# A change to a kernel

A Trainium2 kernel in raw Bass for eight cores. Each change is traced through the code before it is run; then its result is given, and at the end why.

## The inputs

From the reference program:

~~~python
D_MODEL = 1024
BATCH = 8
SEQ = 2048
DEPTH = 1
N_ATTN_HEADS = 8
HEAD_DIM = 64
D_ATTN = N_ATTN_HEADS * HEAD_DIM
D_POOL = D_MODEL - D_ATTN
POOL_WINDOWS = (2, 4, 8, 16)
N_POOL_GROUPS = len(POOL_WINDOWS)
POOL_GROUP_DIM = D_POOL // N_POOL_GROUPS
D_MIX = D_ATTN + D_POOL
D_IN_PROJ = 3 * D_ATTN + D_POOL
MOBA_BLOCK = 256
MOBA_TOPK = 3
Q_CHUNK = 128
ROPE_THETA = 10000.0
D_FF = ((8 * D_MODEL // 3 + 127) // 128) * 128
CONV_WIDTH = 3
RMS_EPS = 1e-6
NEG_INF = -1e30
kernel_name = "hybrid_moba_pool_convffn_layer"
def setup_inputs(seed: int = 0) -> dict:
    key = jax.random.key(seed)
    ks = jax.random.split(key, 16)
    f32 = jnp.float32
    def nrm(k, shape, scale):
        return jax.random.normal(k, shape, f32) * scale
    return {
        "x": nrm(ks[0], (BATCH, SEQ, D_MODEL), 1.0),
        "norm_mix_pre": 1.0 + nrm(ks[1], (DEPTH, D_MODEL), 0.05),
        "w_in": nrm(ks[2], (DEPTH, D_MODEL, D_IN_PROJ), D_MODEL ** -0.5),
        "w_pool": nrm(ks[3], (DEPTH, N_POOL_GROUPS, POOL_GROUP_DIM, POOL_GROUP_DIM), POOL_GROUP_DIM ** -0.5),
        "b_pool": nrm(ks[4], (DEPTH, D_POOL), 0.01),
        "pool_scale": 1.0 + nrm(ks[5], (DEPTH, D_POOL), 0.1),
        "w_out": nrm(ks[6], (DEPTH, D_MIX, D_MODEL), D_MIX ** -0.5),
        "norm_mix_post": 1.0 + nrm(ks[7], (DEPTH, D_MODEL), 0.05),
        "norm_ffn_pre": 1.0 + nrm(ks[8], (DEPTH, D_MODEL), 0.05),
        "w_up": nrm(ks[9], (DEPTH, D_MODEL, 2 * D_FF), D_MODEL ** -0.5),
        "conv_w": nrm(ks[10], (DEPTH, CONV_WIDTH, 1, 2 * D_FF), CONV_WIDTH ** -0.5),
        "conv_b": nrm(ks[11], (DEPTH, 2 * D_FF), 0.01),
        "w_down": nrm(ks[12], (DEPTH, D_FF, D_MODEL), D_FF ** -0.5),
        "norm_ffn_post": 1.0 + nrm(ks[13], (DEPTH, D_MODEL), 0.05),
    }
~~~

## The kernel

This version passes the check below. Parts that the changes do not touch are left out, as marked.

~~~python
import heapq
import numpy as np
from contextlib import ExitStack
import concourse.bass as bass
import concourse.mybir as mybir
from concourse.bass_utils import run_bass_kernel_spmd
from concourse.alu_op_type import AluOpType as ALU
F32 = mybir.dt.float32
BF16 = mybir.dt.bfloat16
AF = mybir.ActivationFunctionType
AX = mybir.AxisListType
S = 2048
D = 1024
NT = 16
NG = 4
H = 8
DH = 64
DFF = 2816
NPAIR = 22
NEG = -30000.0
EPS = 1e-6
SCALE = DH ** -0.5
COMPUTE = ("pe", "act", "dve", "pool")
P_ATT, P_PREP, P_SEC1, P_FFN = 0, 1000000, 2000000, 3000000
class Buf:
    def __init__(self, excl=False):
        self.w = []
        self.r = []
        self.pw = []
        self.excl = excl
    def rd(self):
        return self.w + self.r if self.excl else list(self.w)
    def wr_new(self):
        deps = self.r + self.w
        self.pw = deps
        self.w = []
        self.r = []
        return list(deps)
    def wr_more(self):
        return list(self.pw)
    def all(self):
        return self.r + self.w
class Sched:
    LAT = {("act", "pe"): 0.145, ("dve", "pe"): 0.145, ("pool", "pe"): 0.145, ("pe", "act"): 0.3, ("pe", "dve"): 0.272,
           ("act", "dve"): 0.102, ("act", "pool"): 0.15, ("dve", "act"): 0.093, ("dve", "pool"): 0.143,
           ("pool", "act"): 0.147, ("pool", "dve"): 0.102, ("act", "act"): 0.087, ("dve", "dve"): 0.104,
           ("pool", "pool"): 0.148}
    RATE = 300000.0
    CAST = 230000.0
    def __init__(self, nc, st):
        self.nc = nc
        self.st = st
        self.streams = {e: [] for e in COMPUTE + ("sp",)}
        self.sems = {e: st.enter_context(nc.semaphore("s_" + e)) for e in COMPUTE}
        self.dsem = {}
        self.order = 0
        self.base = 0
    def _collect(self, eng, rd, wr, wp, deps):
        ds = list(deps)
        for b in rd:
            ds += b.rd()
        for b in wr:
            ds += b.wr_new()
        for b in wp:
            ds += b.wr_more()
            if eng == "pe":
                ds += [h for h in b.w if h["eng"] == "pe"]
        return ds
    def _add(self, o, raw, rd, wr, wp, prio=None):
        seen = set()
        o["raw"] = [d for d in raw if id(d) not in seen and not seen.add(id(d))]
        o["idx"] = self.order
        o["prio"] = self.base + self.order if prio is None else prio
        self.order += 1
        self.streams[o["eng"]].append(o)
        for b in rd:
            b.r.append(o)
        for b in list(wr) + list(wp):
            b.w.append(o)
        return o
    @staticmethod
    def cost(eng, n, kind):
        if eng == "pe":
            return max(n, 60) / 2400.0 + 0.0025, n / 2400.0
        if eng == "act":
            occ = 0.051 + n / 1200.0
            if kind == "acc":
# ... lines 88 to 105 left out
        return 0.06, 0.06
    def op(self, eng, fn, rd=(), wr=(), wp=(), deps=(), n=512, kind=None):
        raw = self._collect(eng, rd, wr, wp, deps)
        occ, dur = self.cost(eng, n, kind)
        o = dict(fn=fn, kind="op", sig=False, seq=0, eng=eng, cost=occ, dur=dur)
        return self._add(o, raw, rd, wr, wp)
    def dma(self, queue, key, pairs, rd=(), wr=(), wp=(), deps=(), nbytes=524288, cast=False, prio=None):
        raw = self._collect(queue, rd, wr, wp, deps)
        if key not in self.dsem:
            self.dsem[key] = [self.st.enter_context(self.nc.semaphore("d_" + key)), 0]
        o = dict(kind="dma", key=key, sig=False, seq=0, eng=queue, ndma=len(pairs), nbytes=nbytes, cast=cast,
                 fn=lambda e: [e.dma_start(out=o_, in_=i_) for (o_, i_) in pairs],
                 cost=(0.62 if queue == "pool" else 0.45) * len(pairs))
        return self._add(o, raw, rd, wr, wp, prio)
    def schedule(self):
        ops = [o for s in self.streams.values() for o in s]
# ... lines 122 to 124 left out
        for o in ops:
            for d in o["raw"]:
                users[id(d)].append(o)
            remaining[id(o)] = len(o["raw"])
            ready[id(o)] = 0.0
# ... lines 130 to 138 left out
        for _ in range(len(ops)):
# ... lines 140 to 150 left out
            t, _, e = best
            while wait[e] and wait[e][0][0] <= t + 1e-9:
                c = heapq.heappop(wait[e])
                heapq.heappush(avail[e], c[1:])
# ... lines 155 to 162 left out
            self.est = max(self.est, fin)
            out[e].append(o)
            for u in users[id(o)]:
                if o["kind"] == "dma":
# ... lines 167 to 179 left out
    def emit(self, block):
        self.schedule()
        for e, s in self.streams.items():
            for o in s:
                best = {}
                o["deps"] = []
                for d in o["raw"]:
                    if d["kind"] == "dma":
                        o["deps"].append(d)
                    elif not (d["eng"] == "pe" and e == "pe"):
                        if d["eng"] not in best or best[d["eng"]]["pos"] < d["pos"]:
                            best[d["eng"]] = d
                for d in best.values():
                    d["sig"] = True
                    o["deps"].append(d)
        keyq = {}
        for e, s in self.streams.items():
# ... lines 197 to 228 left out
        block.gpsimd(make("pool"))
        block.scalar(make("act"))
        block.vector(make("dve"))
        block.tensor(make("pe"))
LAST = {}
def build():
    nc = bass.Bass("TRN2", target_bir_lowering=False)
    def din(name, shape):
        return nc.dram_tensor(name, list(shape), F32, kind="ExternalInput").ap()
# ... lines 238 to 254 left out
    out_d = nc.dram_tensor("out", [S, D], F32, kind="ExternalOutput").ap()
    x1_d = nc.dram_tensor("x1s", [S, D], F32, kind="Internal").ap()
    with ExitStack() as st:
        MEM = st.enter_context(nc.sbuf_tensor("MEM", [128, 53184], F32))
        top = [0]
        def carve(n):
            a = top[0]
            top[0] += n
            assert top[0] <= 53184, top[0]
            return a
        def f32v(a, n):
            return MEM[:, a:a + n]
        def b16v(a, n):
            return MEM[:, a:a + n].bitcast(BF16)
        aWIN, aKT, aQT, aVA, aHY = carve(8192), carve(8192), carve(4096), carve(6144), carve(8192)
        aXS, aXN, aRP, aST, aGP, aPL, aPT = carve(4096), carve(1024), carve(4096), carve(1536), carve(1024), carve(2816), carve(2048)
        wqk = [b16v(aWIN + i * 1024, 1024).rearrange("p (c n) -> p c n", c=8) for i in range(4)]
        wvu = [b16v(aWIN + 4096 + i * 2048, 2048).rearrange("p (c n) -> p c n", c=8) for i in range(2)]
# ... lines 273 to 276 left out
        KT = [b16v(aKT + i * 2048, 2048).rearrange("p (h n) -> p h n", h=8) for i in range(4)]
        wst = [f32v(a, 2048).rearrange("p (c n) -> p c n", c=8) for a in (aKT + 2048, aKT + 4096, aKT + 6144, aQT + 2048)]
        QT = [b16v(aQT + i * 2048, 2048).rearrange("p (h n) -> p h n", h=8) for i in range(2)]
        gbuf = [b16v(aQT + i * 512 if i < 4 else (aKT + (i - 4) * 512 if i < 20 else aQT + 2048 + (i - 20) * 512), 512)
                for i in range(NPAIR)]
        VA = b16v(aVA, 6144).rearrange("p (t r n) -> p t r n", t=NT, r=4)
        wd = [b16v(aVA + c * 512 if c < 12 else aWIN + (c - 12) * 512, 512) for c in range(NPAIR)]
        HY = b16v(aHY, 8192).rearrange("p (c n) -> p c n", c=8)
# ... lines 285 to 289 left out
        stg = [[b16v(aST + i * 512 + s * 256, 256) for s in range(2)] for i in range(3)]
        tden = [f32v(aGP + i * 512, 512) for i in range(2)]
        g_fpost = f32v(aGP, 1024)
        poolA = b16v(aPL, 768).rearrange("p (a g n) -> p a g n", a=3, g=4)
        wpool = b16v(aPL + 768, 256).rearrange("p (g n) -> p g n", g=4)
        uring = b16v(aPL + 1024, 1280).rearrange("p (t n) -> p t n", t=5)
        diffs = [b16v(aPL + 2304 + i * 256, 256) for i in range(2)]
        PT = [b16v(aPT + i * 256, 256) for i in range(4)]
# ... lines 298 to 316 left out
        MBT = MEM[0:64, aGM:aGM + 256].bitcast(BF16)
        aT8 = carve(256)
        top8 = f32v(aT8, 256).rearrange("p (a j) -> p a j", j=8)
        MB = b16v(carve(128), 128)
# ... lines 321 to 323 left out
        corr = f32v(aHL + 88, 88).rearrange("p (c k) -> p c k", c=44)
        PS = [st.enter_context(nc.psum_tensor("ps%d" % i, [128, 1024], F32)) for i in range(4)]
        bk = [PS[i // 2][:, (i % 2) * 512:(i % 2) * 512 + 512] for i in range(8)]
        bkh = [b.bitcast(BF16) for b in bk]
        bank = [Buf(excl=True) for _ in range(8)]
        block = st.enter_context(nc.Block())
        sc = Sched(nc, st)
        op, dma = sc.op, sc.dma
        B = {}
        def buf(name):
            if name not in B:
                B[name] = Buf()
            return B[name]
        def W(first, b):
            return dict(wr=[b]) if first else dict(wp=[b])
        sc.base = P_PREP
        dma("act", "c0", [(gcol, gcol_d)], wr=[buf("gcol")], nbytes=4096)
        dma("act", "c1", [(mk, mk_d), (colp, colp_d), (hm, hm_d)], wr=[buf("c1")], nbytes=60000)
        dma("pool", "cst", [(cst, idtri_d)], wr=[buf("cst")], nbytes=131072, cast=True)
        op("pool", lambda e: e.memset(mhalf, -0.5), wr=[buf("mhalf")], n=1, kind="set")
        op("dve", lambda e: e.memset(MEM[64:72, aQT:aQT + 2048], 0.0), wr=[buf("QTm0")], n=1950)
        ones = float(np.array([0x3F803F80], np.uint32).view(np.float32)[0])
        def va_ones(half, deps=()):
            op("dve", lambda e: e.memset(MEM[:, aVA + 3072 * half:aVA + 3072 * half + 3072].rearrange(
                "p (a n) -> p a n", n=96)[:, :, 32:64], ones), wr=[buf("VAones%d" % half)], deps=deps, n=1024)
        va_ones(0)
        op("dve", lambda e: e.memset(kmD, 0.0), wr=[buf("kmD")], n=128)
        def load_x(tt, deps=()):
            s = tt % 4
            dma("sp", "fx%d" % s, [(xs[s], x_d[tt * 128:(tt + 1) * 128, :])], wr=[buf("xs%d" % s)], deps=deps)
        def load_rope(G, deps=()):
            s = G % 2
            dma("sp", "rp%d" % s, [(rpt[s], rope_d[G])], wr=[buf("rp%d" % s)], deps=deps)
        xsrc = {}
        for tt in range(NT):
            xsrc[tt] = (xs[tt % 4], buf("xs%d" % (tt % 4)))
        for i in range(3):
            xsrc[4 + i] = (f32v(aVA + 3072 + 1024 * i, 1024), buf("x%d" % (4 + i)))
        def first_x(tt):
            return dma("sp", "xf%d" % tt, [(xsrc[tt][0], x_d[tt * 128:(tt + 1) * 128, :])], wr=[xsrc[tt][1]])
        WCH = [("qk", i) for i in range(4)] + [("vu", i) for i in range(4)]
        def load_w(n):
            kind, i = WCH[n]
            src = w_qk_d[i] if kind == "qk" else w_vu_d[i]
            dma("sp", "ws%d" % (n % 4), [(wst[n % 4], src)], wr=[buf("ws%d" % (n % 4))], nbytes=1048576)
        def cast_w(n):
            kind, i = WCH[n]
            st_, sb = wst[n % 4], buf("ws%d" % (n % 4))
            for c in range(8):
                dst = wqk[i][:, c, :] if kind == "qk" else wvu[i // 2][:, c, (i % 2) * 256:(i % 2) * 256 + 256]
                db = buf("wqk%d" % i) if kind == "qk" else buf("wvu%d" % (i // 2))
                first = c == 0 and (kind == "qk" or i % 2 == 0)
                if c % 2 == 0:
                    op("dve", lambda e, c=c, dst=dst: e.tensor_scalar(out=dst, in0=st_[:, c, :], scalar1=gcol[:, c:c + 1],
                                                                      scalar2=None, op0=ALU.mult),
                       rd=[sb, buf("gcol")], n=300, kind="x2", **W(first, db))
                else:
                    op("act", lambda e, c=c, dst=dst: e.activation(out=dst, in_=st_[:, c, :], func=AF.Copy,
                                                                   scale=gcol[:, c:c + 1]),
                       rd=[sb, buf("gcol")], n=256, kind="sb", **W(first, db))
        for tt in range(4):
            first_x(tt)
        load_w(0)
        dma("sp", "rp0", [(rpt[0], rope_d[0])], wr=[buf("rp0")])
        for n in range(1, 4):
            load_w(n)
        for tt in range(4, 7):
            first_x(tt)
        dma("sp", "rp1", [(rpt[1], rope_d[1])], wr=[buf("rp1")])
        dma("pool", "c2", [(poolA, poolA_d), (wpool, w_pool_d.rearrange("g i o -> i g o"))], wr=[buf("poolc")],
            nbytes=1048576, cast=True)
        def rsqrt(i, tt):
            v, y, s = rv[i][:, tt:tt + 1], rs[i][:, tt:tt + 1], sq[i][:, tt:tt + 1]
            op("pool", lambda e: e.tensor_scalar(out=v, in0=s, scalar1=1.0 / D, scalar2=EPS, op0=ALU.mult, op1=ALU.add),
               rd=[buf("sq%d_%d" % (i, tt))], wr=[buf("rv%d_%d" % (i, tt))], kind="one")
            op("pool", lambda e: e.tensor_tensor(out=y, in0=v, in1=mhalf, op=ALU.pow),
               rd=[buf("rv%d_%d" % (i, tt)), buf("mhalf")], wr=[buf("rs%d_%d" % (i, tt))], kind="pow")
            return buf("rs%d_%d" % (i, tt))
        hT_b = [buf("hT%d" % t) for t in range(NT)]
        yT_b = [buf("yT%d" % g) for g in range(NG)]
        hT2_b = [buf("hT2_%d" % t) for t in range(NT)]
        VA_b = [buf("VA%d" % t) for t in range(NT)]
        class Ring:
            def __init__(self, ids):
                self.ids = ids
                self.n = 0
            def get(self):
                i = self.ids[self.n % len(self.ids)]
                self.n += 1
                return i
        ring = Ring(list(range(8)))
        nstg = [0]
        def prep_norm(tt, evac):
            xa, xab = xsrc[tt]
            xb = buf("xn%d" % (tt % 2))
            op("act", lambda e: e.activation(out=xn[tt % 2], in_=xa, func=AF.Square, accum_out=sq[0][:, tt:tt + 1]),
               rd=[xab], wr=[xb, buf("sq0_%d" % tt)], n=1024, kind="acc")
            rb = rsqrt(0, tt)
            op("dve", lambda e: e.tensor_scalar(out=xn[tt % 2], in0=xa, scalar1=rs[0][:, tt:tt + 1], scalar2=None, op0=ALU.mult),
               rd=[xab, rb], wr=[xb], n=1024, kind="x2")
            transposes(tt, xb, hT_b[tt], evac, ring.get())
        def transposes(tt, xb, dst_b, evac, b):
            for c in range(8):
                op("pe", lambda e, c=c: e.transpose(out=bkh[b][:, c * 128:(c + 1) * 128],
                                                    in_=xn[tt % 2][:, c * 128:(c + 1) * 128], identity=ident),
                   rd=[xb, buf("cst")], n=128, **W(c == 0, bank[b]))
            op(evac, lambda e: (e.copy if evac == "act" else e.tensor_copy)(
                out=HY[:, :, tt * 128:(tt + 1) * 128], in_=bkh[b].rearrange("p (c n) -> p c n", c=8)),
               rd=[bank[b]], wr=[dst_b], n=1024, kind=None if evac == "act" else "x2")
        def qk_unit(G, kind, hg):
            wi = (0 if kind == "k" else 2) + hg
            bb = [ring.get(), ring.get()]
            for s in range(2):
                for c in range(8):
                    op("pe", lambda e, c=c, s=s: e.matmul(bk[bb[s]], lhsT=wqk[wi][:, c, s * 128:(s + 1) * 128],
                                                          rhs=HY[:, c, G * 512:(G + 1) * 512], start=(c == 0), stop=(c == 7)),
                       rd=[buf("wqk%d" % wi)] + hT_b[4 * G:4 * G + 4], **W(c == 0, bank[bb[s]]))
            rb = buf("rp%d" % (G % 2))
            t_b = [buf("rt%d" % i) for i in range(4)]
            for i, (s, a) in enumerate(((0, 0), (0, 1), (1, 1), (1, 0))):
                op("dve", lambda e, i=i, s=s, a=a: e.tensor_tensor(out=rtmp[i], in0=bk[bb[s]], in1=rpt[G % 2][:, a, :],
                                                                  op=ALU.mult),
                   rd=[bank[bb[s]], rb], wr=[t_b[i]])
            k_ = nstg[0] % 3
            nstg[0] += 1
            sb_ = [buf("stg%d_%d" % (k_, s)) for s in range(2)]
            op("pool", lambda e: e.tensor_tensor(out=stg[k_][0], in0=rtmp[0], in1=rtmp[2], op=ALU.subtract),
               rd=[t_b[0], t_b[2]], wr=[sb_[0]])
            op("pool", lambda e: e.tensor_tensor(out=stg[k_][1], in0=rtmp[3], in1=rtmp[1], op=ALU.add),
               rd=[t_b[1], t_b[3]], wr=[sb_[1]])
            if kind == "k":
                dst, db = KT[G], buf("KT%d_%d" % (G, hg))
                alias = buf("ws%d" % (G - 1)).all() if G else []
            else:
                dst, db = QT[G % 2], buf("QT%d_%d" % (G % 2, hg))
                alias = buf("ws3").all() if G == 1 else []
            for s in range(2):
                dma("pool" if G == 0 else "sp", "sg%d%d_%d" % (G == 0, k_, s), [(dst[32 * s:32 * s + 32, 4 * hg:4 * hg + 4, :], stg[k_][s])],
                    rd=[sb_[s]], deps=alias, nbytes=131072, **W(s == 0, db))
            if kind == "k":
                for s in range(2):
                    op("dve", lambda e, s=s: e.tensor_reduce(out=ksum[:, s, :], in_=stg[k_][s].rearrange("p (j n) -> p j n", j=2),
                                                             axis=AX.X, op=ALU.add),
                       rd=[sb_[s]], wr=[buf("ksum%d" % s)])
                    op("dve", lambda e, s=s: e.tensor_tensor(
                        out=kmD[:, hg, s, :, 2 * G:2 * G + 2], in0=ksum[:, s, :].unsqueeze(1).to_broadcast([128, 4, 2]),
                        in1=hm.unsqueeze(2).to_broadcast([128, 4, 2]), op=ALU.mult),
                       rd=[buf("ksum%d" % s), buf("c1")], wp=[buf("kmD")], n=8)
            return k_
        def gating(G, ks):
            b = ring.get()
            g_v = bk[b][:, 0:256]
            first = [True]
            for i in range(4):
                for hg in range(2):
                    for s in range(2):
                        op("pe", lambda e, i=i, hg=hg, s=s: e.matmul(
                            g_v[:, i * 64 + hg * 32:i * 64 + hg * 32 + 32], lhsT=stg[ks[hg]][s][:, i * 128:(i + 1) * 128],
                            rhs=kmD[:, hg, s, :, :].rearrange("p h j -> p (h j)"), start=(s == 0), stop=(s == 1)),
                           rd=[buf("stg%d_%d" % (ks[hg], s)), buf("kmD")], n=64, **W(first[0], bank[b]))
                        first[0] = False
            def tab(a):
                return mk[:, a, 2 * G:2 * G + 2, :].unsqueeze(2).to_broadcast([128, 2, 16, 8])
            def v4(ap):
                return ap.rearrange("p (q r j) -> p q r j", q=2, r=16)
            gmb, tpb = buf("gm"), buf("top8")
            op("dve", lambda e: e.tensor_tensor(out=v4(gm), in0=v4(g_v), in1=tab(0), op=ALU.add),
               rd=[bank[b], buf("c1")], wr=[gmb], n=256)
            for r in range(32):
                op("dve", lambda e, r=r: e.max(out=top8[:, r, :], in_=gm[:, r * 8:(r + 1) * 8]),
                   rd=[gmb], n=8, **W(r == 0, tpb))
            gm3 = gm.rearrange("p (a j) -> p a j", j=8)
            op("dve", lambda e: e.tensor_tensor(out=gm3, in0=gm3, in1=top8[:, :, 2:3].to_broadcast([128, 32, 8]), op=ALU.is_ge),
               rd=[tpb], wr=[gmb], n=256)
            op("dve", lambda e: e.tensor_tensor(out=v4(gm), in0=v4(gm), in1=tab(1), op=ALU.mult), rd=[buf("c1")], wr=[gmb], n=256)
            for q in range(2):
                op("dve", lambda e, q=q: e.tensor_tensor(
                    out=MB[:, q * 128:(q + 1) * 128].rearrange("p (i j h) -> p i h j", i=2, h=8),
                    in0=gm[:, q * 128:(q + 1) * 128].rearrange("p (i h j) -> p i h j", i=2, h=8),
                    in1=mk[:, 2, 2 * G + q, :].unsqueeze(1).unsqueeze(1).to_broadcast([128, 2, 8, 8]), op=ALU.add),
                   rd=[gmb, buf("c1")], n=128, **W(q == 0, buf("MB")))
            mT = bkh[b][0:64, 512:1024]
            for i in range(4):
                op("pe", lambda e, i=i: e.transpose(out=mT[:, i * 128:(i + 1) * 128], in_=MB[:, i * 64:(i + 1) * 64],
                                                    identity=ident),
                   rd=[buf("MB"), buf("cst")], n=128, **W(i == 0, bank[b]))
            op("dve", lambda e: e.tensor_copy(out=MBT, in_=mT), rd=[bank[b]], wr=[gmb])
            dma("sp", "mbt", [(QT[G % 2][64:72, :, :], MBT)], rd=[gmb],
                wr=[buf("QTm%d" % (G % 2))], nbytes=60000)
        def vu1(tt, s):
            b = ring.get()
            for c in range(8):
                op("pe", lambda e, c=c: e.matmul(bk[b], lhsT=HY[:, c, tt * 128:(tt + 1) * 128], rhs=wvu[s][:, c, :],
                                                 start=(c == 0), stop=(c == 7)),
                   rd=[buf("wvu%d" % s), hT_b[tt]], **W(c == 0, bank[b]))
            if s == 0:
                for r in range(2):
                    op("act", lambda e, r=r: e.copy(
                        out=VA[:, tt, :, 128 * r:128 * r + 64],
                        in_=bk[b].rearrange("p (r two n) -> p r two n", two=2, n=64)[:, :, r, :]),
                       rd=[bank[b]], n=256, **W(r == 0, VA_b[tt]))
            else:
                op("act", lambda e: e.copy(out=uring[:, tt % 5, :], in_=bk[b]), rd=[bank[b]], wr=[buf("ur%d" % (tt % 5))])
        def pool_mix(G):
            yT_b[G].r = sum([hT_b[4 * G + i].all() for i in range(4)], [])
            for g in range(4):
                b = [ring.get(), ring.get()]
                for i in range(4):
                    tt = 4 * G + i
                    op("pe", lambda e, g=g, i=i, tt=tt, b=b: e.matmul(
                        bk[b[0]][:, i * 128:(i + 1) * 128], lhsT=uring[:, tt % 5, g * 128:(g + 1) * 128],
                        rhs=poolA[:, 2 if tt == 0 else 0, g, :], start=True, stop=(tt == 0)),
                       rd=[buf("ur%d" % (tt % 5)), buf("poolc")], n=128, **W(i == 0, bank[b[0]]))
                    if tt > 0:
                        op("pe", lambda e, g=g, i=i, tt=tt, b=b: e.matmul(
                            bk[b[0]][:, i * 128:(i + 1) * 128], lhsT=uring[:, (tt - 1) % 5, g * 128:(g + 1) * 128],
                            rhs=poolA[:, 1, g, :], start=False, stop=True),
                           rd=[buf("ur%d" % ((tt - 1) % 5)), buf("poolc")], wp=[bank[b[0]]], n=128)
                df = diffs[g % 2]
                op("act", lambda e, df=df, b=b: e.copy(out=df, in_=bk[b[0]]), rd=[bank[b[0]]], wr=[buf("df%d" % (g % 2))])
                op("pe", lambda e, g=g, df=df, b=b: e.matmul(bk[b[1]], lhsT=wpool[:, g, :], rhs=df, start=True, stop=True),
                   rd=[buf("df%d" % (g % 2)), buf("poolc")], wr=[bank[b[1]]])
                op("dve", lambda e, g=g, b=b: e.tensor_scalar(
                    out=HY[:, 4 + g, G * 512:(G + 1) * 512], in0=bk[b[1]], scalar1=colp[:, g:g + 1],
                    scalar2=colp[:, 4 + g:5 + g], op0=ALU.add, op1=ALU.mult),
                   rd=[bank[b[1]], buf("c1")], **W(g == 0, yT_b[G]))
        def attn(G):
            nkt = 4 * G + 4
            its = [(h, kt) for h in range(H) for kt in range(nkt)]
            N = len(its)
            def qk(n):
                h, kt = its[n]
                nd = kt - 4 * G
                c0 = max(0, nd) * 128
                b = n % 2
                op("pe", lambda e: e.matmul(bk[b][:, c0:512], lhsT=KT[kt // 4][0:72, h, (kt % 4) * 128:(kt % 4) * 128 + 128],
                                            rhs=QT[G % 2][0:72, h, c0:512], start=True, stop=(nd < 0)),
                   rd=[buf("KT%d_%d" % (kt // 4, h // 4)), buf("QT%d_%d" % (G % 2, h // 4)), buf("QTm%d" % (G % 2)),
                       buf("KTind%d" % (kt // 4))], wr=[bank[b]], n=512 - c0)
                if nd >= 0:
                    op("pe", lambda e: e.matmul(bk[b][:, c0:c0 + 128], lhsT=ident, rhs=tri, start=False, stop=True),
                       rd=[buf("cst")], wp=[bank[b]], n=128)
            qk(0)
            qk(1)
            for n in range(N):
                h, kt = its[n]
                c0 = max(0, kt - 4 * G) * 128
                b, p = n % 2, n % 4
                pb = 2 + h % 2
                op("act", lambda e, c0=c0, b=b, p=p: e.activation(out=PT[p][:, c0:512], in_=bk[b][:, c0:512], func=AF.Exp,
                                                                  scale=SCALE),
                   rd=[bank[b]], wr=[buf("PT%d" % p)], n=512 - c0)
                op("pe", lambda e, h=h, kt=kt, c0=c0, p=p, pb=pb: e.matmul(
                    bk[pb][:, c0:512], lhsT=VA[:, kt, h // 2, 64 * (h % 2):64 * (h % 2) + 128], rhs=PT[p][:, c0:512],
                    start=(kt == 0), stop=(kt == nkt - 1)),
                   rd=[buf("PT%d" % p), VA_b[kt], buf("VAones%d" % (kt // 8))], n=512 - c0, **W(kt == 0, bank[pb]))
                if n + 2 < N:
                    qk(n + 2)
                if kt == nkt - 1:
                    r = h % 2
                    v0, d0 = 64 * r, 64 * (1 - r)
                    tb, rcb, rib = buf("tden%d" % r), buf("rec%d" % r), buf("rinv%d" % r)
                    op("dve", lambda e, pb=pb, r=r, d0=d0: e.transpose(out=tden[r][d0:d0 + 64, :], in_=bk[pb][d0:d0 + 64, :]),
                       rd=[bank[pb]], wr=[tb])
                    op("dve", lambda e, r=r, v0=v0, d0=d0: e.reciprocal(
                        out=rec[v0:v0 + 64, r, :], in_=tden[r][d0:d0 + 64, :].rearrange("p (b k) -> p b k", k=32)[:, :, 0]),
                       rd=[tb], wr=[rcb], n=16, kind="x8")
                    op("dve", lambda e, r=r, v0=v0: e.transpose(
                        out=rinv[r][v0:v0 + 64, :], in_=rec[v0:v0 + 64, r, :].unsqueeze(2).to_broadcast([64, 16, 32])),
                       rd=[rcb], wr=[rib])
                    op("dve", lambda e, h=h, pb=pb, r=r, v0=v0: e.tensor_tensor(
                        out=HY[v0:v0 + 64, h // 2, G * 512:(G + 1) * 512], in0=bk[pb][v0:v0 + 64, :],
                        in1=rinv[r][v0:v0 + 64, :], op=ALU.mult),
                       rd=[bank[pb], rib], wp=[yT_b[G]])
        x1w = [None] * NT
        bulk = []
        def pair_rd(p):
            return [bank[2 * p], bank[2 * p + 1]]
        def sec1(tt):
            G, s, p = tt // 4, tt % 4, 2 + tt % 2
            load_x(tt)
            for dh in range(2):
                for c in range(8):
                    op("pe", lambda e, c=c, dh=dh: e.matmul(
                        PS[p][:, dh * 512:(dh + 1) * 512], lhsT=HY[:, c, tt * 128:(tt + 1) * 128],
                        rhs=w_out_sb[:, c, dh * 512:(dh + 1) * 512], start=(c == 0), stop=(c == 7)),
                       rd=[yT_b[G], buf("w_out%d" % dh)], **W(c == 0, bank[2 * p + dh]))
            xb, nb, xsb = buf("xn%d" % (tt % 2)), buf("n1a%d" % (tt % 2)), buf("xs%d" % s)
            op("act", lambda e: e.activation(out=xn[tt % 2], in_=PS[p][:, :], func=AF.Square, accum_out=sq[1][:, tt:tt + 1]),
               rd=pair_rd(p), wr=[xb, buf("sq1_%d" % tt)], n=1024, kind="acc")
            rb = rsqrt(1, tt)
# ... lines 615 to 619 left out
            x1w[tt] = dma("sp", "x1w%d" % s, [(x1_d[tt * 128:(tt + 1) * 128, :], xs[s])], rd=[xsb])
            op("act", lambda e: e.activation(out=xn[tt % 2], in_=xs[s], func=AF.Square, accum_out=sq[2][:, tt:tt + 1]),
               rd=[xsb], wr=[xb, buf("sq2_%d" % tt)], n=1024, kind="acc")
            rb2 = rsqrt(2, tt)
# ... lines 624 to 631 left out
        def load_wu(n):
            s = n % 4
            dma("pool", "wu%d" % s, [(wu[s], w_up_d[n % NPAIR])], wr=[buf("wu%d" % s)], deps=wu_alias[s] if n < 4 else (),
                nbytes=1048576, cast=True)
        def up_section(g, pairs, alias_tA, alias_g):
            prev = [None]
            halo_al = union(["c1"])
            for p in range(NPAIR):
                n = g * NPAIR + p
                ws = n % 4
                for half in range(2):
# ... lines 643 to 646 left out
                    for c in range(8):
                        for tb in range(2):
                            op("pe", lambda e, c=c, half=half, pr=pr, ws=ws, tb=tb: e.matmul(
# ... lines 650 to 652 left out
                               rd=[buf("wu%d" % ws)] + hT2_b[8 * g + 4 * tb:8 * g + 4 * tb + 4],
                               **W(c == 0, bank[2 * pr + tb]))
                    pb = pair_rd(pr)
                    op("act", lambda e, pr=pr, ch=ch, ts=ts: e.activation(
                        out=tA[ts], in_=PS[pr][:, :], func=AF.Identity, scale=cwb[:, ch, 2:3], bias=cwb[:, ch, 3:4]),
                       rd=pb + [buf("cwb")], wr=[tA_b[ts]], deps=alias_tA if u < 4 else (), n=1024, kind="ptr")
# ... lines 659 to 673 left out
                if g == 0:
                    load_wd(p, buf("wu%d" % ws).pw[-1:])
                def fin(n=n, p=p):
                    tg, tv = (2 * n) % 4, (2 * n + 1) % 4
                    op("act", lambda e: e.activation(out=tA[tg], in_=tA[tg], func=AF.Silu), rd=[tA_b[tg]], wr=[tA_b[tg]],
                       n=1024, kind="sb")
                    op("pool", lambda e: e.tensor_tensor(out=gbuf[p], in0=tA[tg], in1=tA[tv], op=ALU.mult),
                       rd=[tA_b[tg], tA_b[tv]], wr=[g_b[p]], deps=alias_g(p) if g == 0 else (), n=1024)
                if prev[0] is not None:
                    prev[0]()
                prev[0] = fin
            prev[0]()
        outs = []
        def down(g):
            for i in range(8):
                tt = 8 * g + i
                p, s = i % 4, tt % 4
                xsb = buf("xs%d" % s)
                dma("sp", "x%d" % s, [(xs[s], x1_d[tt * 128:(tt + 1) * 128, :])], wr=[xsb], deps=[x1w[tt]])
                order = [(dh, c) for c in range(NPAIR) for dh in range(2)] if i == 0 else \
                    [(dh, c) for dh in range(2) for c in range(NPAIR)]
                for dh, c in order:
                    op("pe", lambda e, c=c, dh=dh, i=i, p=p: e.matmul(
                        bk[2 * p + dh], lhsT=gbuf[c][:, i * 128:(i + 1) * 128], rhs=wd[c][:, dh * 512:(dh + 1) * 512],
                        start=(c == 0), stop=(c == NPAIR - 1)),
                       rd=[g_b[c], buf("wd%d" % c)], **W(c == 0, bank[2 * p + dh]))
                nb = buf("n1b%d" % (tt % 2))
                op("act", lambda e, p=p, tt=tt: e.activation(out=n1b[tt % 2], in_=PS[p][:, :], func=AF.Square,
                                                             accum_out=sq[0][:, tt:tt + 1]),
                   rd=pair_rd(p), wr=[nb, buf("sq0_%d" % tt)], deps=n1_alias, n=1024, kind="acc")
                rb = rsqrt(0, tt)
                op("dve", lambda e, p=p, tt=tt: e.scalar_tensor_tensor(
                    out=n1b[tt % 2], in0=PS[p][:, :], scalar=rs[0][:, tt:tt + 1], in1=g_fpost, op0=ALU.mult, op1=ALU.mult),
                   rd=pair_rd(p) + [rb, buf("g3")], wr=[nb], n=1024)
                op("dve", lambda e, tt=tt, s=s: e.tensor_tensor(out=xs[s], in0=n1b[tt % 2], in1=xs[s], op=ALU.add),
                   rd=[nb], wr=[xsb], n=1024)
                outs.append(dma("sp", "o%d" % s, [(out_d[tt * 128:(tt + 1) * 128, :], xs[s])], rd=[xsb]))
        def union(names):
            return sum([buf(n).all() for n in names], [])
        def prep(G):
            sc.base = P_PREP
            for tt in range(4 * G, 4 * G + 4):
                prep_norm(tt, "act" if tt < 8 and tt % 2 else "dve")
            if G == 0:
                first_x(7)
                for n in range(4):
                    cast_w(n)
                    load_w(n + 4)
                bulk.append(buf("ws3").w[-1])
            for g in ([0] if G == 0 else [1, 2, 3] if G == 1 else []):
                dma("pool", "blk%d" % g, [(KT[g][64:72, :, :], blk_d[:, g * 512:(g + 1) * 512].unsqueeze(1).to_broadcast([8, H, 512]))],
                    wr=[buf("KTind%d" % g)], deps=buf("ws%d" % (g - 1)).all() if g else [], nbytes=65536, cast=True)
            if G == 1:
                op("dve", lambda e: e.memset(MEM[64:72, aQT + 2048:aQT + 4096], 0.0), wr=[buf("QTm1")], deps=buf("ws3").all(), n=1950)
            if G == 1:
                xal = sum([xsrc[i][1].all() for i in (4, 5, 6)], [])
                for t in range(8, NT):
                    VA_b[t].r = list(xal)
                va_ones(1, xal)
            ks = []
            for kind, hg in (("k", 0), ("k", 1), ("q", 0), ("q", 1)):
                k_ = qk_unit(G, kind, hg)
                if kind == "q":
                    ks.append(k_)
            if G >= 2:
                gating(G, ks)
            for s in range(2):
                if G == 0:
                    cast_w(4 + 2 * s)
                    cast_w(5 + 2 * s)
                if G == 1 and s == 1:
                    pool_mix(0)
                for tt in range(4 * G, 4 * G + 4):
                    vu1(tt, s)
            if 1 <= G < 3:
                for tt in range(4 * G + 4, 4 * G + 8):
                    load_x(tt, bulk)
                load_rope(G + 1, bulk)
            if G > 0:
                pool_mix(G)
        prep(0)
        ring = Ring([4, 5, 6, 7])
        sc.base = P_ATT
        attn(0)
        prep(1)
        sc.base = P_ATT
        attn(1)
        prep(2)
        prep(3)
        sc.base = P_SEC1
        w_al = union(["wvu0", "wvu1"])
        w_out_v = w_out_d.rearrange("(c p) n -> p c n", p=128)
        for i in range(2):
            dma("pool", "wout%d" % i, [(w_out_sb[:, :, i * 512:(i + 1) * 512], w_out_v[:, :, i * 512:(i + 1) * 512])],
                wr=[buf("w_out%d" % i)], deps=union(["wqk%d" % i for i in range(4)]), nbytes=2097152, cast=True)
        dma("sp", "g12", [(g_post, gains_d[0]), (g_fpre, gains_d[1])], wr=[buf("g12")], deps=w_al, nbytes=1048576)
        dma("sp", "cwb", [(cwb, cwb_d)], wr=[buf("cwb")], deps=union(["top8"]), nbytes=90000)
        for i in range(2):
            buf("n1a%d" % i).r = list(w_al)
        sc.base = P_ATT
        attn(2)
        sc.base = P_SEC1
        for tt in range(8):
            sec1(tt)
        sc.base = P_ATT
        attn(3)
        dma("sp", "g3", [(g_fpost, gains_d[2])], wr=[buf("g3")], deps=union(["tden0", "tden1"]))
        wu_alias[0] = union(["poolc"])
        wu_alias[1] = union(["ur%d" % i for i in range(5)])
        pt_al = union(["PT%d" % i for i in range(4)] + ["rinv0", "rinv1"])
        wu_alias[2] = wu_alias[3] = pt_al
        sc.base = P_SEC1
        for tt in range(8, 16):
            sec1(tt)
        sc.base = P_FFN
        for n in range(4):
            load_wu(n)
        va_al = union(["VA%d" % t for t in range(NT)] + ["VAones0", "VAones1"])
        wo_al = union(["w_out0", "w_out1", "g12"])
        w_down_v = w_down_d.rearrange("(c p) n -> p c n", p=128)
        rp_al = union(["rp0", "rp1"] + ["rt%d" % i for i in range(4)])
        q_al = [union(["QT%d_0" % s, "QT%d_1" % s, "QTm%d" % s]) for s in range(2)]
        k_al = union(["KT%d_%d" % (g, h) for g in range(NG) for h in range(2)] + ["KTind%d" % g for g in range(NG)])
        def alias_g(p):
            return q_al[0] if p < 4 else (k_al if p < 20 else q_al[1])
        def pairs(u):
            return u % 2 if u < 10 else (u - 10) % 4
        def load_wd(c, dep=()):
            dma("pool", "wd%d" % c, [(wd[c], w_down_v[:, c, :])], wr=[buf("wd%d" % c)],
                deps=(va_al if c < 12 else wo_al) + list(dep), cast=True)
        n1_alias = ()
        for i in range(2):
            buf("n1b%d" % i).r = buf("n1a%d" % i).all()
        up_section(0, pairs, rp_al, alias_g)
        hb, cb_ = buf("halo"), buf("corr")
        op("pool", lambda e: e.tensor_tensor(out=corr[:, :, 0], in0=halo[:, :, 1], in1=cwb[:, :, 1], op=ALU.mult),
           rd=[hb, buf("cwb")], wr=[cb_], n=44)
        op("pool", lambda e: e.tensor_tensor(out=corr[:, :, 1], in0=halo[:, :, 1], in1=cwb[:, :, 0], op=ALU.mult),
           rd=[hb, buf("cwb")], wp=[cb_], n=44)
        op("pool", lambda e: e.tensor_tensor(out=halo[:, :, 0], in0=halo[:, :, 0], in1=cwb[:, :, 0], op=ALU.mult),
           rd=[buf("cwb")], wr=[hb], n=44)
# ... lines 815 to 819 left out
        op("sp", lambda e: e.nop(), deps=outs)
        sc.emit(block)
        LAST["sched"] = sc
    return nc
def host_prep(inputs):
# ... lines 825 to 827 left out
    w_qk = np.empty((4, 128, 8, 256), f)
    for i, (off, hg) in enumerate(((512, 0), (512, 1), (0, 0), (0, 1))):
        for s in range(2):
            for h in range(4):
                a = off + (4 * hg + h) * 64 + 32 * s
                w_qk[i, :, :, s * 128 + h:s * 128 + 128:4] = wi4[:, :, a:a + 32].transpose(1, 0, 2)
    w_vu = np.stack([wi4[:, :, 1024 + 256 * i:1280 + 256 * i].transpose(1, 0, 2) for i in range(4)])
# ... lines 835 to 881 left out
_NC_CACHE = {}
def kernel(**inputs):
    shared = host_prep(inputs)
    x = np.asarray(inputs["x"], np.float32)
    if "nc" not in _NC_CACHE:
        _NC_CACHE["nc"] = build()
    nc = _NC_CACHE["nc"]
    in_maps = [dict(shared, x=np.ascontiguousarray(x[b])) for b in range(8)]
    res = run_bass_kernel_spmd(nc, in_maps, core_ids=list(range(8)))
    return np.stack([r["out"] for r in res.results], axis=0).astype(np.float32)
~~~

## The check

Each version is built for the chip and then run in the instruction-level simulator with its race detector on. The run must end, and the outputs must be finite and agree with the reference within bounds. A version can fail by a data race, a semaphore race, a deadlock, NaN or inf, wrong values, a read of memory that it has not written, or a refusal by the build. The simulator fills memory that was never written with NaN and refuses most reads of bytes that still belong to an earlier tile.

## Change 1, to the kernel above

~~~diff
--- before.py
+++ after.py
@@ -359,6 +359,7 @@
             xsrc[tt] = (xs[tt % 4], buf("xs%d" % (tt % 4)))
         for i in range(3):
             xsrc[4 + i] = (f32v(aVA + 3072 + 1024 * i, 1024), buf("x%d" % (4 + i)))
+        xsrc[7] = (f32v(aGP, 1024), buf("x7"))
         def first_x(tt):
             return dma("sp", "xf%d" % tt, [(xsrc[tt][0], x_d[tt * 128:(tt + 1) * 128, :])], wr=[xsrc[tt][1]])
         WCH = [("qk", i) for i in range(4)] + [("vu", i) for i in range(4)]
@@ -387,7 +388,7 @@
         dma("sp", "rp0", [(rpt[0], rope_d[0])], wr=[buf("rp0")])
         for n in range(1, 4):
             load_w(n)
-        for tt in range(4, 7):
+        for tt in range(4, 8):
             first_x(tt)
         dma("sp", "rp1", [(rpt[1], rope_d[1])], wr=[buf("rp1")])
         dma("pool", "c2", [(poolA, poolA_d), (wpool, w_pool_d.rearrange("g i o -> i g o"))], wr=[buf("poolc")],
@@ -715,7 +716,6 @@
             for tt in range(4 * G, 4 * G + 4):
                 prep_norm(tt, "act" if tt < 8 and tt % 2 else "dve")
             if G == 0:
-                first_x(7)
                 for n in range(4):
                     cast_w(n)
                     load_w(n + 4)
@@ -729,6 +729,8 @@
                 xal = sum([xsrc[i][1].all() for i in (4, 5, 6)], [])
                 for t in range(8, NT):
                     VA_b[t].r = list(xal)
+                for i in range(2):
+                    buf("tden%d" % i).r = xsrc[7][1].all()
                 va_ones(1, xal)
             ks = []
             for kind, hg in (("k", 0), ("k", 1), ("q", 0), ("q", 1)):
~~~

### Trace

1. The diff, hunk by hunk.
   - Hunk 1 adds `xsrc[7] = (f32v(aGP, 1024), buf("x7"))`, so tile 7 of x moves from `xs[3]` to MEM columns aGP..aGP+1023.
   - Hunk 2 widens the early loop to `range(4, 8)`, so `xf7` is issued after `xf6` and before `rp1`.
   - Hunk 3 drops `first_x(7)` from `prep(0)`.
   - Hunk 4, in `prep(1)`, sets `buf("tden%d" % i).r = xsrc[7][1].all()` for i = 0, 1.

2. Size and operands. `aGP` is `carve(1024)` in an F32 tensor, and x7 needs 1024 fp32 columns, so it fits exactly and nothing is carved anew. The ACT Square and the DVE `tensor_scalar` read fp32 SBUF, which is legal for both. This closes.

3. Is tile 7 loaded exactly once, before its read? The loop issues `xf4`..`xf7`, and the removed call was the only other one. `prep_norm(7)` has `rd=[xab]` with `xab = buf("x7")`, which holds the DMA handle. Load-to-read is closed under that name. Key `xf7` was already a separate semaphore.

4. What becomes of `xs[3]`? Its users are tile 3 in `prep(0)`, then `load_x(11, bulk)`. `load_x` uses `wr=[buf("xs3")]`, which collects tile 3's Square and scale. The missing tile-7 use leaves no stale wait, and `bulk` is taken from `buf("ws3").w[-1]`, untouched. Closed.

5. Who else owns aGP? `tden = [f32v(aGP + i * 512, 512) ...]` and `g_fpost = f32v(aGP, 1024)`. The latter is loaded by `g3` with `deps=union(["tden0", "tden1"])`, after every attention. It follows the last `tden` accesses, which after hunk 4 also carry x7's users. The early conflict is with `tden`.

6. Recording order at the bottom of `build` is `prep(0)`, `attn(0)`, `prep(1)`, `attn(1)`. Dependencies are collected when `op` is called. Does `attn(0)` see hunk 4's assignment? It runs only `if G == 1`, so all of `attn(0)` has been recorded before it.

7. First trip in `attn(0)`: h=0, kt=3, r=0, d0=64. The DVE transpose writes `tden[0][64:128, :]` with `rd=[bank[pb]], wr=[tb]`. `buf("tden0")` is empty then, so `wr_new` returns nothing and the only raw dependency is the bank. h=1 writes `tden[1][0:64, :]` with no x7 dependency either. Middle trip h=4 depends on `tden0`'s older ops; last trip h=7 on `tden1`'s. None names `xf7` or a reader of x7.

8. The opposing side is recorded later: `prep_norm(7)` in `prep(1)`, Square with `rd=[xab]` and scale with `rd=[xab, rb]`, both over all 128 partitions. Neither names `tden`. So no recorded edge orders `xf7` and its two readers with the `tden` writes of `attn(0)`.

9. Could another chain order them? `attn(0)` carries priority base `P_ATT` = 0 against `P_PREP` = 1000000, so it is preferred wherever both are ready. If the scale of tile 7 landed earlier on the DVE stream, its wait on `rs0_7` would order Square and load before the later DVE transpose, though not the scale's own read, which would still need a wait or an explicit drain. That depends on the schedule.
   Ring use in `prep(0)` is 4 + 8 + 4 + 4 gets: the s=0 `vu1` tiles use banks 4..7 and the s=1 tiles banks 0..3. Tiles 4 and 5 then transpose into banks 4 and 5, behind `vu1` s=0. Square of tile 7 rewrites `xn[1]`, so it must wait for tile 5's transposes. Those have lower priority than the s=1 matmuls and attention's matmuls, and Square 7 competes with attention's Exp on ACT. Reading x7 after the first `tden` write is plausible; `schedule` and `cost` are partly left out, so the order is not determined.

10. The correct neighbour pattern differs: `VA_b[t].r = list(xal)` for t = 8..15 is set in `prep(1)`, but those tiles are first written after that, by `va_ones(1, xal)` and later `vu1` calls. `tden` was already written in `attn(0)`.

11. Does overwriting `.r` lose something else? It discards `attn(0)`'s reciprocal readers. `attn(1)`'s transpose reads a bank whose matmul waited for `attn(0)`'s final multiply, which waited on `rinv` and so on the reciprocal. That chain replaces the lost edge.

12. Weighing. Loading, space, `xs[3]` and the lost readers close. The remaining fault is x7 in aGP against `attn(0)`'s `tden` writes, whose protection is recorded one attention too late. Only a favourable static order could hide it. If tile 7 is read later, the transpose overwrites live x data unordered with the ACT read, and wrong values would follow from that race. The forecast is a data race on the aGP columns.

Verdict before the run: it fails with a data race (chance of passing: 27 in 100).

### Result

The version failed with a data race.

~~~text
RaceCondition: Single-core race (core 0)
READ(MEM) without proper synchronization with prior op WRITE(MEM) which is DVE instruction #72, but this READ is only synchronized with DVE instructions through #70.
Prior Instruction I-2887 : DVE StreamTranspose out=[dt.float32@MEM_set+3449344:[[53184, 64], [1, 512]]] in=[dt.float32@ps1_set+65536:[[1024, 64], [1, 512]]]  update:S[s_dve]++1
Current Instruction I-1225 : ACT Activation out=[dt.bfloat16@MEM_set+78848:[[106368, 128], [1, 1024]], dt.float32@MEM_set+51591:[[53184, 128], [1, 1]]] in=[dt.float32@MEM_set+45568:[[53184, 128], [1, 1024]], 0, 1, 0] func=ActivationFunctionType.Square  update:S[s_act]++1
~~~

## Trying a fix

Steps 7 and 8 found it: I-2887 is the `tden[0]` transpose (3449344 = 64 * 53184 + 45568), I-1225 tile 7's Square from column 45568, synchronized through DVE #70, not #72. x7 needs a home first rewritten after `prep_norm(7)` is recorded: VA tiles 5..7, ones deferred.

~~~diff
--- before.py
+++ after.py
@@ -345,5 +345,6 @@
         ones = float(np.array([0x3F803F80], np.uint32).view(np.float32)[0])
         def va_ones(half, deps=()):
-            op("dve", lambda e: e.memset(MEM[:, aVA + 3072 * half:aVA + 3072 * half + 3072].rearrange(
+            lo, hi = (1536, 6144) if half else (0, 1536)
+            op("dve", lambda e: e.memset(MEM[:, aVA + lo:aVA + hi].rearrange(
                 "p (a n) -> p a n", n=96)[:, :, 32:64], ones), wr=[buf("VAones%d" % half)], deps=deps, n=1024)
         va_ones(0)
@@ -360,5 +361,5 @@
         for i in range(3):
             xsrc[4 + i] = (f32v(aVA + 3072 + 1024 * i, 1024), buf("x%d" % (4 + i)))
-        xsrc[7] = (f32v(aGP, 1024), buf("x7"))
+        xsrc[7] = (f32v(aVA + 2048, 1024), buf("x7"))
         def first_x(tt):
             return dma("sp", "xf%d" % tt, [(xsrc[tt][0], x_d[tt * 128:(tt + 1) * 128, :])], wr=[xsrc[tt][1]])
@@ -578,5 +579,5 @@
                     bk[pb][:, c0:512], lhsT=VA[:, kt, h // 2, 64 * (h % 2):64 * (h % 2) + 128], rhs=PT[p][:, c0:512],
                     start=(kt == 0), stop=(kt == nkt - 1)),
-                   rd=[buf("PT%d" % p), VA_b[kt], buf("VAones%d" % (kt // 8))], n=512 - c0, **W(kt == 0, bank[pb]))
+                   rd=[buf("PT%d" % p), VA_b[kt], buf("VAones%d" % min(kt // 4, 1))], n=512 - c0, **W(kt == 0, bank[pb]))
                 if n + 2 < N:
                     qk(n + 2)
@@ -727,9 +728,7 @@
                 op("dve", lambda e: e.memset(MEM[64:72, aQT + 2048:aQT + 4096], 0.0), wr=[buf("QTm1")], deps=buf("ws3").all(), n=1950)
             if G == 1:
-                xal = sum([xsrc[i][1].all() for i in (4, 5, 6)], [])
-                for t in range(8, NT):
+                xal = sum([xsrc[i][1].all() for i in (4, 5, 6, 7)], [])
+                for t in range(4, NT):
                     VA_b[t].r = list(xal)
-                for i in range(2):
-                    buf("tden%d" % i).r = xsrc[7][1].all()
                 va_ones(1, xal)
             ks = []
~~~

x7 now fills VA columns 2048..3071, below x4 at 3072. `attn(0)` reads only tiles 0..3, columns 0..1535. The ones memset splits into 16 and 48 groups of 96; the second waits for all x4..x7 users, as do the `vu1` copies of tiles 4..15, recorded later. `attn(1)` reads both ones buffers. The risk is an alias in a left-out line, but that region already had to keep its ones, so passing is likely. Chance of passing: 88 in 100.

The patched version passed the check.

The run confirms that the message's race is gone and that nothing else failed; the patched version was not run on a chip. It is a cure: x7's loader and readers are recorded before the ones and `vu1` writes that reuse its columns, and those writes collect them through `xal`. Tile 7 still loads early without `xs[3]`. Given up are `aGP` as its home and the early ones of tiles 4..7; tiles 4 and 8..15, outside x7, also wait for it.

## Why change 1 failed

The rule comes from the code: dependencies are collected when `op` is called, so the new owner's first write must find the early users already recorded, through a registered alias or its own `deps`, unless another chain orders them. Hunk 4 registered the alias one attention too late. Moving that hunk before `attn(0)` would not have been enough: `prep(1)` records tile 7's two readers, so `xsrc[7][1].all()` would have held the load alone. The original kernel kept tile 7 in `xs[3]`, tracked as `xs3`.

A chip could be harmed too: the Trainium skill's page "Trainium Architecture — The Big Picture" calls unsynced access by independent engines to the same memory a real hazard. In the simulated order the transpose comes first; in that order, if `xf7` has landed by then, its write alone replaces 512 columns of x7 in half the partitions before the Square reads them (chip not run).

The trace in hindsight. Steps 6 to 8 decided it, and they hold. Step 9's ring count of 20 gets is right by the printed lines. Step 9 left the order open because `schedule` and `cost` are partly left out; the failing run settled it. The failing pair agrees with step 7's h=0 case in buffer, partitions and bank, though the message does not name h. Step 11's replacement chain for the lost reciprocal readers holds by the printed lines, but no run tested it: the patched version drops the `tden` assignment and so loses no readers.

To carry over. When a change parks early data in a region owned by a later buffer under another name, check that the first recorded write of that later buffer is ordered after the early load and every early reader, by a registered alias, by `deps` or by another chain. An alias or `deps` can carry only the readers that are recorded before that write.
